# A change to a kernel

A Trainium2 kernel in Tile. Each change is traced through the code before it is run; then its result is given, and at the end why.

## The inputs

From the reference program:

~~~python
D_MODEL = 2048
BATCH = 1
SEQ = 128
DEPTH = 1
DEC_BATCH = 1
DEC_SEQ = 256
PAST_LEN = 128
GRID_W = 64
MLSTM_WIDTH = D_MODEL // 2
N_HEADS = 8
HEAD_DIM = MLSTM_WIDTH // N_HEADS
POOL_WIDTH = D_MODEL - MLSTM_WIDTH
POOL_WINDOWS = (2, 4, 8, 16)
N_POOL_GROUPS = len(POOL_WINDOWS)
POOL_GROUP_DIM = POOL_WIDTH // N_POOL_GROUPS
N_GATES = 4
PROJ_WIDTH = 4 * MLSTM_WIDTH + N_GATES * N_HEADS + POOL_WIDTH
D_FF = 4 * D_MODEL
CHUNK = 128
N_MOD = 6
EPS = 1e-6
kernel_name = "hymba_mlstm_pool_flow_step"
_drawn_inputs = setup_inputs
def setup_inputs(seed: int = 0) -> dict:
    key = jax.random.key(seed)
    ks = jax.random.split(key, 20)
    nrm = jax.random.normal
    f32 = jnp.float32
    x_prompt = nrm(ks[0], (BATCH, SEQ, D_MODEL), f32)
    x_sample = nrm(ks[1], (DEC_BATCH, DEC_SEQ, D_MODEL), f32)
    c = nrm(ks[2], (DEC_BATCH, D_MODEL), f32)
    state_C = 0.5 * nrm(ks[3], (DEC_BATCH, DEPTH, 2, N_HEADS, HEAD_DIM, HEAD_DIM), f32)
    state_n = 0.5 * nrm(ks[4], (DEC_BATCH, DEPTH, 2, N_HEADS, HEAD_DIM), f32)
    state_m = 0.5 * nrm(ks[5], (DEC_BATCH, DEPTH, 2, N_HEADS), f32)
    c_ctx = nrm(ks[6], (D_MODEL,), f32)
    w_in = nrm(ks[7], (DEPTH, D_MODEL, PROJ_WIDTH), f32) * D_MODEL ** -0.5
    ib = 0.1 * nrm(ks[8], (DEPTH, 2, N_HEADS), f32)
    fb = jnp.linspace(3.0, 6.0, N_HEADS, dtype=f32) + 0.1 * nrm(ks[9], (DEPTH, 2, N_HEADS), f32)
    gate_bias = jnp.stack([ib[:, 0], fb[:, 0], ib[:, 1], fb[:, 1]], axis=1)
    mlstm_norm_w = 1.0 + 0.1 * nrm(ks[10], (DEPTH, MLSTM_WIDTH), f32)
    pool_w = nrm(ks[11], (DEPTH, N_POOL_GROUPS, POOL_GROUP_DIM, POOL_GROUP_DIM), f32) * POOL_GROUP_DIM ** -0.5
    pool_scale = 1.0 + 0.1 * nrm(ks[12], (DEPTH, POOL_WIDTH), f32)
    w_out = nrm(ks[13], (DEPTH, MLSTM_WIDTH + POOL_WIDTH, D_MODEL), f32) * (MLSTM_WIDTH + POOL_WIDTH) ** -0.5
    ada_w = nrm(ks[14], (DEPTH, D_MODEL, N_MOD * D_MODEL), f32) * (0.5 * D_MODEL ** -0.5)
    ada_b = 0.02 * nrm(ks[15], (DEPTH, N_MOD * D_MODEL), f32)
    norm_w = 1.0 + 0.1 * nrm(ks[16], (DEPTH, 4, D_MODEL), f32)
    w1 = nrm(ks[17], (DEPTH, D_MODEL, D_FF), f32) * D_MODEL ** -0.5
    w2 = nrm(ks[18], (DEPTH, D_FF, D_MODEL), f32) * D_FF ** -0.5
    return {"x_prompt": x_prompt, "x_sample": x_sample, "c": c,
            "state_C": state_C, "state_n": state_n, "state_m": state_m,
            "c_ctx": c_ctx, "w_in": w_in, "gate_bias": gate_bias, "mlstm_norm_w": mlstm_norm_w,
            "pool_w": pool_w, "pool_scale": pool_scale, "w_out": w_out,
            "ada_w": ada_w, "ada_b": ada_b, "norm_w": norm_w, "w1": w1, "w2": w2}
def setup_inputs(seed=0):
    import zlib
    import numpy as np
    out = dict(_drawn_inputs(seed))
    spreads = {}
    factors = {'state_C': 5.431, 'state_n': 8.0, 'state_m': 8.0, 'mlstm_norm_w': 3.875}
    for name, (base, spread) in spreads.items():
        noise = np.random.default_rng([zlib.crc32(name.encode()), seed]).standard_normal(out[name].shape)
        drawn = base * np.exp(spread * noise) if base else spread * noise
        out[name] = __import__('jax').numpy.asarray(drawn.astype(out[name].dtype))
    for name, factor in factors.items():
        out[name] = (out[name] * factor).astype(out[name].dtype)
    return out
~~~

## The kernel

This version passes the check below. Parts that the changes do not touch are left out, as marked.

~~~python
from contextlib import ExitStack
import concourse.bass as bass
import concourse.tile as tile
from concourse import mybir
from concourse._compat import with_exitstack
F32 = mybir.dt.float32
F32R = mybir.dt.float32r
AF = mybir.ActivationFunctionType
ALU = mybir.AluOpType
AX = mybir.AxisListType
P = 128
D = 2048
KT = D // P
NTOK = 384
NH = 8
M = 1024
DFF = 8192
EPS = 1e-6
WINDOWS = (2, 4, 8, 16)
GROUPS = ((0, 128), (128, 384))
C_ID, C_ONE, C_SEL, C_U, C_NU, C_L, C_NL, C_PC, C_PL = 0, 1, 2, 3, 4, 5, 6, 7, 11
N_CST = 15
N_SLOT = 55
N_W = 4
N_ADA = 4
N_E = 1
XT_AT = 0
ADA_STEPS = (4, 0, 4, 0, 0)
X_ORDER = "tatatatattaatabata"
N_X = 4
RATE_GF = 0.4
RATE_GS = 0.25
S_FIRST, S_LAST, N_LAST = 1, 6, 2
LAG = 4
RATES = (1.5, 1.3, 1.3)
GATE_AT = 1, 6, 10
@with_exitstack
def hymba_kernel(
    ctx: ExitStack,
    tc: tile.TileContext,
    x_prompt, x_sample, c, state_C, state_n, state_m, c_ctx, w_in, gate_bias, mlstm_norm_w,
    pool_w, pool_scale, w_out, ada_w, ada_b, norm_w, w1, w2, consts,
    y_prompt, y_sample, new_C, new_n, new_m,
):
    nc = tc.nc
    w_in, w_out, w1, w2, ada_w = w_in[0], w_out[0], w1[0], w2[0], ada_w[0]
    const = ctx.enter_context(tc.tile_pool(name="const", bufs=1))
    wp = ctx.enter_context(tc.tile_pool(name="wp", bufs=3))
    slots = ctx.enter_context(tc.tile_pool(name="slots", bufs=N_SLOT))
    ada_scope = ExitStack()
    adap = ada_scope.enter_context(tc.tile_pool(name="adap", bufs=1, side="right"))
    psum = ctx.enter_context(tc.tile_pool(name="psum", bufs=8, space=bass.MemoryType.PSUM))
    dram = ctx.enter_context(tc.tile_pool(name="dram", bufs=1, space=bass.MemoryType.DRAM))
    def slot(name, dt=F32):
        return slots.tile([P, 386], dt, tag="t", name=name)
    def bank(name):
        return psum.tile([P, 512], F32, tag="ps", name=name)
    cst = const.tile([P, 3, P], F32, name="cst")
    cs_src = consts.rearrange("p (n q) -> p n q", q=P)
    ident = cst[:, C_ID, :]
    ones = cst[:, C_ONE, :]
    cc = const.tile([P, 2, 16], F32, name="cc")
    vp_scope, pre_scope = ExitStack(), ExitStack()
    vp = vp_scope.enter_context(tc.tile_pool(name="vp", bufs=1))
    pre = pre_scope.enter_context(tc.tile_pool(name="pre", bufs=1))
    prm = pre.tile([P, 2, P], F32, name="prm")
    masks = vp.tile([P, N_CST - 3, P], F32, name="masks")
    vsb = [vp.tile([P, NH, 129], F32, name=f"v{i}") for i in range(3)]
    gsb = vp.tile([P, 3, 32], F32, name="gsb")
    x_tok = [pre.tile([P, D], F32, tag=f"x{i}", name=f"xtok{i}") for i in range(3)]
# ... lines 71 to 79 left out
    gbias = const.tile([P, 32], F32, name="gbias")
    nc.gpsimd.dma_start(gbias, gate_bias[0].rearrange("g h -> (g h)").partition_broadcast(P))
    mprev = const.tile([40, 3], F32, name="mprev")
# ... lines 83 to 85 left out
    mhalf = const.tile([P, 8], F32, name="mhalf")
# ... lines 87 to 89 left out
    cT = adap.tile([P, 16, 38], F32, name="cT")
    nc.vector.memset(cT, 0.0)
    sg = const.tile([P, 2, 16], F32, name="sg")
# ... lines 93 to 97 left out
    prmT = const.tile([P, 176], F32, name="prmT")
# ... lines 99 to 102 left out
    def load_w(pieces, name, n=1024, after=(), later=None):
        raw = wp.tile([P, 1024], F32, tag="raw", name=f"raw_{name}", bufs=3)
        a = pieces[0][1].shape[1]
        rv = raw[:, 0:n].rearrange("p (a b) -> p a b", a=a)
        for off, src in pieces:
            load_w.ins = nc.sync.dma_start(rv[:, :, off:off + src.shape[2]], src).ins
        hi = wp.tile([P, 1024], F32R, tag="hi", name=f"hi_{name}", bufs=N_W)
        lo = wp.tile([P, 1024], F32R, tag="lo", name=f"lo_{name}", bufs=N_W)
        with ExitStack() as es:
            for ins in after:
                es.enter_context(tc.issue_after(ins))
            nc.scalar.activation(hi[:, 0:n], raw[:, 0:n], AF.Copy)
            low = lambda: nc.vector.tensor_tensor(lo[:, 0:n], raw[:, 0:n], hi[:, 0:n].bitcast(F32), op=ALU.subtract)
            if later is None:
                low()
            else:
                later.append(low)
        return (hi[:, 0:n].rearrange("p (a b) -> p a b", a=a), lo[:, 0:n].rearrange("p (a b) -> p a b", a=a))
    def mm3(ps, lh, ll, rh, rl, start, stop):
        nc.tensor.matmul(ps, lh, rh, start=start, stop=False)
        nc.tensor.matmul(ps, lh, rl, start=False, stop=False)
        mm3.ins = nc.tensor.matmul(ps, ll, rh, start=False, stop=stop).ins
    def wview(w):
        return w.rearrange("(k p) n -> p k n", p=P)
    class Feed:
        def __init__(self, gen, rate):
            self.gen, self.rate, self.due = gen, rate, 0.0
        def __call__(self):
            self.due += self.rate
            while self.due >= 1.0:
                self.due -= 1.0
                next(self.gen, None)
        def finish(self):
            for _ in self.gen:
                pass
    steps_done = []
    def gemm_T(w, cols, xs, n, evac, feeds=(), korder=(0, 1, 2, 3), name="g", hold=None):
        wv = wview(w)
        acc = {}
        for g, c0 in enumerate(cols):
            for o in range(2):
                acc[g, o] = bank(f"acc_{name}_{c0}_{o}")
        beside = hold or (lambda ki, g: steps_done[-LAG] if len(steps_done) >= LAG else ())
        for ki, kc in enumerate(korder):
            for g, c0 in enumerate(cols):
                hi, lo = load_w([(0, wv[:, 4 * kc:4 * kc + 4, c0:c0 + 256])], f"{name}_{c0}_{kc}", after=beside(ki, g))
                for k in range(4):
                    xh, xl = xs(4 * kc + k)
                    for o in range(2):
                        mm3(acc[g, o][:, 0:n], hi[:, k, o * P:(o + 1) * P], lo[:, k, o * P:(o + 1) * P],
                            xh[:, 0:n], xl[:, 0:n], ki == 0 and k == 0, ki == 3 and k == 3)
                steps_done.append([])
                for f in feeds:
                    f()
        for g, c0 in enumerate(cols):
            for o in range(2):
                evac(c0 // P + o, acc[g, o])
    def split_T(src, name, n=NTOK):
        hi, lo = slot(f"{name}h", F32R), slot(f"{name}l", F32R)
        nc.scalar.activation(hi[:, 0:n], src, AF.Copy)
        nc.vector.tensor_tensor(lo[:, 0:n], src, hi[:, 0:n].bitcast(F32), op=ALU.subtract)
        return hi, lo
    def rstd_cols(out, ss, n, scale):
        nc.vector.tensor_scalar(out, ss, scale, EPS, op0=ALU.mult, op1=ALU.add)
        nc.gpsimd.tensor_tensor(out, out, mhalf[:, 0:n], op=ALU.pow)
    def bcast_row(col, name, ps=None):
        dg = slot(f"dg_{name}")
        dgv = dg[:, 0:NTOK].rearrange("p (i t) -> p i t", t=P)
        nc.vector.tensor_tensor(dgv, ident.unsqueeze(1).to_broadcast([P, 3, P]), col.unsqueeze(2).to_broadcast([P, 3, P]), op=ALU.mult)
        ps = bank(f"bc_{name}") if ps is None else ps
        nc.tensor.matmul(ps[:, 0:NTOK], ones, dg[:, 0:NTOK], start=True, stop=True)
        return ps
    mod = const.tile([P, 6, KT, 2], F32, name="mod")
    aw = ada_w.rearrange("(p j) n -> p j n", j=16)
    def ada_gate(parts, raws):
        n = len(parts)
        ps = bank("ada_gate")
        for b, (i, k0, _) in enumerate(parts):
            j0 = 0
            while j0 < 16:
# ... lines 183 to 190 left out
                for j, slab in run:
                    g = j % 4
                    nc.tensor.matmul(ps[32 * g:32 * g + 32], cT[:, j, 6 - 2 * b:38 - 2 * b], slab,
                                     start=b == 0 and j < 4, stop=b == n - 1 and j >= 12)
                if b < n - 1 or j0 < 16:
                    yield
        yield from ada_rows(parts, ps)
    def ada_mat(parts, tags=("ada",), raws=None):
        n, nk = len(parts), parts[0][2]
        w, nj = nk * P, 8 // nk
        ps = bank(f"ada_{parts[0][0]}_{parts[0][1]}")
        for b, (i, k0, _) in enumerate(parts):
            c0 = i * D + k0 * P
            for j0 in range(0, 16, nj):
                tag = tags[b % len(tags)]
                raw = raws.pop(0) if raws else None
                if raw is None:
                    raw = (wp if tag == "lo" else adap).tile([P, nj, w], F32, tag=tag, name=f"ada_raw_{i}_{k0}_{j0}", bufs=N_W if tag == "lo" else N_ADA)
                    nc.sync.dma_start(raw, aw[:, j0:j0 + nj, c0:c0 + w])
                for a in range(nj):
                    j = j0 + a
                    g = j % 4
                    nc.tensor.matmul(ps[32 * g:32 * g + 32, 0:w], cT[:, j, 6 - 2 * b:38 - 2 * b], raw[:, a, :],
                                     start=b == 0 and j < 4, stop=b == n - 1 and j >= 12)
                if b < n - 1 or j0 + nj < 16:
                    yield
        yield from ada_rows(parts, ps)
    def ada_rows(parts, ps):
        n, nk = len(parts), parts[0][2]
        w = nk * P
        sb = adap.tile([P, 512], F32, tag="adasb", name=f"ada_sb_{parts[0][0]}_{parts[0][1]}", bufs=1)
        with tc.high_priority():
            nc.scalar.activation(sb[:, 0:w], ps[:, 0:w], AF.Copy)
        yield
        at = 256 if w <= 256 else 0
        for k in range(nk):
            nc.tensor.matmul(ps[:, at + 8 * k:at + 8 * k + 2 * n], sb[:, k * P:(k + 1) * P], cst[:, C_SEL, 0:2 * n], start=True, stop=True)
        for b, (i, k0, _) in enumerate(parts):
            ada_finish(i, k0, nk, ps[:, at:at + 8 * nk].rearrange("p (k r) -> p k r", r=8)[:, :, 2 * b:2 * b + 2])
        yield
    def ada_finish(i, k0, nk, ps):
        v = mod[:, i, k0:k0 + nk, :]
        nc.vector.tensor_tensor(
            v, ps,
            abias[:, i, k0:k0 + nk].unsqueeze(2).to_broadcast([P, nk, 2]), op=ALU.add)
        if i in (1, 4):
            w = nw[:, i // 2, k0:k0 + nk].unsqueeze(2).to_broadcast([P, nk, 2])
            nc.vector.scalar_tensor_tensor(v, v, 1.0, w, op0=ALU.add, op1=ALU.mult)
        elif i in (2, 5):
            w = nw[:, 1 if i == 2 else 3, k0:k0 + nk].unsqueeze(2).to_broadcast([P, nk, 2])
            nc.vector.tensor_tensor(v, v, w, op=ALU.mult)
    vec = {}
    def ada_vec(i, c, n):
        acc = vec["acc"].tile([P, 2, n], F32, tag="adaacc", name=f"ada_acc_{i}_{c}", bufs=1)
        c0, nj = i * D + c, vec["slab"] // n
        def load(t):
            raw = vec["pool"].tile([P, nj, n], F32, tag="ada", name=f"ada_raw_{i}_{c}_{t}", bufs=vec["bufs"])
            nc.sync.dma_start(raw, aw[:, nj * t:nj * t + nj, c0:c0 + n])
            return raw
        beside = vec.get("beside", {})
        raw = load(0)
        yield
        for t in range(16 // nj):
            if t in beside:
                next(beside[t], None)
            ahead = load(t + 1) if t < 16 // nj - 1 else None
            for a in range(nj):
                for g in range(2):
                    cj = sg[:, g, nj * t + a:nj * t + a + 1]
                    if t == 0 and a == 0:
                        nc.vector.tensor_scalar(acc[:, g, :], raw[:, a, :], cj, None, op0=ALU.mult)
                    else:
                        nc.vector.scalar_tensor_tensor(acc[:, g, :], raw[:, a, :], cj, acc[:, g, :], op0=ALU.mult, op1=ALU.add)
            raw = ahead
            if ahead is not None:
                yield
        yield
        w = n // 2
        nk = w // P
        if "end" in beside:
            next(beside["end"], None)
        ps = bank(f"adav_{i}_{c}")
        for h in range(2):
            for g in range(2):
                r = 32 * (2 * h + g)
                nc.tensor.matmul(ps[r:r + 32, 0:w], ones[:, 0:32], acc[:, g, h * w:(h + 1) * w], start=True, stop=True)
        sb = vec["pool"].tile([P, 512], F32, tag="adasb", name=f"adav_sb_{i}_{c}", bufs=1)
        nc.scalar.activation(sb[:, 0:w], ps[:, 0:w], AF.Copy)
        yield
        pf = bank(f"adaf_{i}_{c}")
        for k in range(nk):
            nc.tensor.matmul(pf[:, 4 * k:4 + 4 * k], sb[:, k * P:(k + 1) * P], ident[:, 0:P:32], start=True, stop=True)
        for h in range(2):
            ada_finish(i, c // P + nk * h, nk, pf[:, 0:4 * nk].rearrange("p (k r) -> p k r", r=4)[:, :, 2 * h:2 * h + 2])
        yield
    ksteps = [(k, 2) for k in range(0, KT, 2)]
    NS = len(ksteps)
    def first_ada():
        for k0, nk in ksteps:
            if k0 == 0:
                yield from ada_mat([(1, k0, nk)])
                yield from ada_mat([(0, k0, nk)], ("lo",))
            elif k0 == 2:
                yield from ada_mat([(0, k0, nk), (1, k0, nk)])
            else:
                yield from ada_eight(k0)
    def ada_eight(k0):
        ps = bank(f"ada_{k0}")
        raws = []
        for m in (3, 3, 2):
            for _ in range(m):
                i, j0 = divmod(4 * len(raws), 16)
                raw = (spare.pop(0) if len(raws) < 4 else
                       adap.tile([P, 4, 256], F32, tag="ada", name=f"ada_raw_{i}_{k0}_{j0}", bufs=N_ADA))
                if len(raws) < 4:
                    spare.append(raw)
                nc.sync.dma_start(raw, aw[:, j0:j0 + 4, i * D + k0 * P:i * D + k0 * P + 256])
                raws.append(raw)
            if m == 3:
                yield
        for b, i in enumerate((0, 1)):
            for j in range(16):
                g = j % 4
                nc.tensor.matmul(ps[32 * g:32 * g + 32, 0:256], cT[:, j, 6 - 2 * b:38 - 2 * b], raws[4 * i + j // 4][:, j % 4, :],
                                 start=b == 0 and j < 4, stop=b == 1 and j >= 12)
        yield from ada_rows([(0, k0, 2), (1, k0, 2)], ps)
    ada0 = first_ada()
    pp = bank("pp")
    nc.tensor.transpose(pp[:, 0:96], prm[0:96, 1, :], ident[0:96, 0:96])
    nc.tensor.transpose(pp[:, 96:176], prm[0:80, 0, :], ident[0:80, 0:80])
    nc.vector.tensor_copy(prmT[:, 80:176], pp[:, 0:96])
    nc.vector.tensor_copy(prmT[:, 0:80], pp[:, 96:176])
    ssq = const.tile([P, 3, 2], F32, name="ssq")
    junk = wp.tile([P, 1024], F32, tag="hi", name="junk", bufs=N_W)
    rx = const.tile([P, 3], F32, name="rx")
# ... lines 326 to 328 left out
    xT_dram = dram.tile([P, KT, NTOK], F32, name="xT_dram")
    xT = []
    rbc = pre.tile([P, NTOK], F32, name="rbc")
    ss = const.tile([P, 3], F32, name="ss")
    nc.vector.tensor_reduce(ss, ssq, axis=AX.X, op=ALU.add)
    rstd_cols(rx, ss, 3, 1.0 / D)
    xt_late = []
    def transpose_x(k, later=False):
        ps = bank(f"xt_{k}")
        for i in range(3):
            nc.tensor.transpose(ps[:, i * P:(i + 1) * P], x_tok[i][:, k * P:(k + 1) * P], ident)
        t = slot(f"xT{k}")
        xT.append(t)
        def copy():
            if k % 2:
                nc.scalar.activation(t[:, 0:NTOK], ps[:, 0:NTOK], AF.Copy)
            else:
                nc.vector.tensor_copy(t[:, 0:NTOK], ps[:, 0:NTOK])
        if later:
            xt_late.append(copy)
        else:
            copy()
    for op in X_ORDER:
        if op == "t":
            transpose_x(len(xT))
        elif op == "a":
            next(ada0)
        else:
            nc.vector.tensor_copy(rbc, bcast_row(rx, "rx")[:, 0:NTOK])
    h = []
    wv_in = wview(w_in)
    U0, V0 = 4 * M + 32, 2 * M
    u_sb = [pre.tile([P, D], F32, tag=f"x{i}", name=f"u{i}") for i in range(3)]
    spare = [t.rearrange("p (j c) -> p j c", c=256) for t in (*(t[:, M:] for t in u_sb), masks[:, 0:8].rearrange("p n q -> p (n q)"))]
    for i in range(3):
        nc.gpsimd.memset(vsb[i][:, :, 128:129], 1.0)
    chunks = [("u", 0, 512), ("u", 512, 512), ("v", 0, 3), ("v", 3, 3), ("v", 6, 2)]
    def make_h(s, between=None):
        ts = []
        for k in range(ksteps[s][0], sum(ksteps[s])):
            t, hi, lo = slot(f"hm{k}"), slot(f"hh{k}", F32R), slot(f"hl{k}", F32R)
            ts.append((k, t, hi, lo))
            for g, (a, b) in enumerate(GROUPS):
                nc.vector.scalar_tensor_tensor(t[:, a:b], xT[k][:, a:b], mod[:, 1, k, g:g + 1], rbc[:, a:b], op0=ALU.mult, op1=ALU.mult)
        if between is not None:
            between()
        for k, t, hi, lo in ts:
            for g, (a, b) in enumerate(GROUPS):
                i1 = nc.scalar.activation(hi[:, a:b], t[:, a:b], AF.Identity, bias=mod[:, 0, k, g:g + 1])
                i2 = nc.vector.scalar_tensor_tensor(lo[:, a:b], t[:, a:b], mod[:, 0, k, g:g + 1], hi[:, a:b].bitcast(F32), op0=ALU.add, op1=ALU.subtract)
            h.append((hi, lo))
        return i1.ins, i2.ins
    def load_chunk(s, ci, after=(), later=None):
        kind, c0, w = chunks[ci]
        ks = slice(ksteps[s][0], sum(ksteps[s]))
        if kind == "u":
            n, pieces = w, [(0, wv_in[:, ks, U0 + c0:U0 + c0 + w])]
        else:
            n, pieces = w * P, [(0, wv_in[:, ks, V0 + c0 * P:V0 + (c0 + w) * P])]
            if c0 == 6:
                pieces.append((n, wv_in[:, ks, 4 * M:4 * M + 32]))
                n += 32
        return load_w(pieces, f"{kind}_{c0}_{s}", ksteps[s][1] * n, after, later) + (n,)
    lo_later = []
    w_first = load_chunk(0, 0, later=lo_later)
    def shift_rows():
        for _ in range(2):
            transpose_x(len(xT), True)
        next(ada0)
        for _ in range(2):
            transpose_x(len(xT), True)
    h_ins = make_h(0, shift_rows)
    lo_later[0]()
    for copy in xt_late:
        copy()
    order.close()
    order2 = ExitStack()
    order2.enter_context(tc.manual_schedule(engines={mybir.EngineType.PE}))
    for s in range(NS):
        for ci, (kind, c0, w) in enumerate(chunks):
            k0, nk = ksteps[s]
            hi, lo, n = w_first if s == 0 and ci < 2 else load_chunk(s, ci, h_ins if s == 0 else ())
            if s == NS - 1 and ci == 4:
                with tc.issue_after(load_w.ins):
                    nc.sync.dma_start(masks, cs_src[:, 3:N_CST])
            acc = [bank(f"{kind}_{c0}_{s}_{i}") for i in range(3)]
            ways = ((0, 0), (1, 0), (0, 1))
            for ps in [ways[n:n + 1] for n in range(3)] if s == ci == 0 else [ways]:
                for k in range(nk):
                    for i in range(3):
                        for a, b in ps:
                            nc.tensor.matmul(acc[i][:, 0:n], h[k0 + k][a][:, i * P:(i + 1) * P], (hi, lo)[b][:, k, :],
                                             start=k == 0 and a + b == 0, stop=k == nk - 1 and b == 1)
                    if ci == 3 and k == 0:
                        next(ada0, None)
            if s == ci == 0:
                w_first = load_chunk(0, 1, h_ins)
            if s == 0 and ci == XT_AT:
                while len(xT) < KT:
                    transpose_x(len(xT))
            for _ in range((ADA_STEPS if s == 0 else (1, 1, 1, 0, 0))[ci]):
                next(ada0, None)
            if ci == 3 and s < NS - 1:
                make_h(s + 1)
            for i in range(3):
                if kind == "u":
                    dst, src = u_sb[i][:, c0:c0 + w], acc[i][:, 0:n]
                else:
                    dst, src = vsb[i][:, c0:c0 + w, 0:128], acc[i][:, 0:w * P].rearrange("p (h e) -> p h e", e=P)
                if s == 0:
                    nc.scalar.activation(dst, src, AF.Copy)
                else:
                    nc.vector.tensor_tensor(dst, src, dst, op=ALU.add)
                if kind == "v" and c0 == 6:
                    nc.vector.tensor_tensor(gsb[:, i, :], acc[i][:, w * P:n], gbias if s == 0 else gsb[:, i, :], op=ALU.add)
    order2.close()
    hx = lambda k: h[k]
    mix = [None] * KT
    def pooling():
        for gi in range(4):
            ph = []
            for ct in range(2):
                ps = bank(f"pool_{gi}_{ct}")
                for i in range(3):
                    c0 = gi * 256 + ct * P
                    nc.tensor.matmul(ps[:, i * P:(i + 1) * P], u_sb[i][:, c0:c0 + P], masks[:, (C_PC if i == 0 else C_PL) + gi - 3, :], start=True, stop=True)
                ph.append(split_T(ps[:, 0:NTOK], f"p{gi}{ct}"))
            hi, lo = load_w([(0, pool_w[0, gi].rearrange("(k p) n -> p k n", p=P))], f"pw{gi}", n=512)
            yield
            for dt_ in range(2):
                ps = bank(f"poolo_{gi}_{dt_}")
                for ct in range(2):
                    s = slice(dt_ * P, (dt_ + 1) * P)
                    mm3(ps[:, 0:NTOK], hi[:, ct, s], lo[:, ct, s], ph[ct][0][:, 0:NTOK], ph[ct][1][:, 0:NTOK], ct == 0, ct == 1)
# ... lines 463 to 469 left out
    acol = vp.tile([P, 3, 2, 8], F32, name="acol")
    ecol = vp.tile([P, 3, 8, 2], F32, name="ecol")
    gcol = vp.tile([P, 3, 2, 8], F32, name="gcol")
    glast = vp.tile([P, 40], F32, name="glast")
    nT = vp.tile([P, 16], F32, name="nT")
    mrow = vp.tile([104, 3, P], F32R, name="mrow")
    pick = vp.tile([104, 40], F32R, name="pick")
    def gates():
        lf = vp.tile([P, 3, 2, 8], F32, name="lf")
        lt = vp.tile([P, 3, 2, 8], F32, name="lt")
        n_in = vp.tile([16, P], F32, name="n_in")
# ... lines 481 to 494 left out
        yield
        ps_a, ps_b = bank("ps_a"), bank("ps_b")
        tri = ((C_U, C_NU), (C_L, C_NL))
        for i in range(3):
            cols = slice(i * P, (i + 1) * P)
            for part in range(3):
                for d in range(2):
                    r = slice(32 * d, 32 * d + 8)
                    if part == 0:
                        nc.tensor.matmul(ps_a[r, cols], gv[:, i, d, 0, :], ident, start=True, stop=False)
                    elif part == 1:
                        nc.tensor.matmul(ps_a[r, cols], lf[:, i, d, :], masks[:, tri[d][1] - 3, :], start=False, stop=True)
                    else:
                        nc.tensor.matmul(ps_b[r, cols], lf[:, i, d, :], masks[:, tri[d][0] - 3, :], start=True, stop=True)
        for d in range(2):
            r = slice(32 * d, 32 * d + 8)
            nc.vector.tensor_copy(aS[r], ps_a[r, 0:NTOK].rearrange("p (i t) -> p i t", t=P))
            nc.scalar.activation(bS[r], ps_b[r, 0:NTOK].rearrange("p (i t) -> p i t", t=P), AF.Copy)
        mnew = vp.tile([40, 1], F32, name="mnew")
# ... lines 514 to 532 left out
        gd = vp.tile([40, 40], F32, name="gd")
# ... lines 534 to 537 left out
        for src, dst in ((aS, acol), (bS, ecol), (gS, gcol)):
            ps = bank("ps_col")
            i0 = 1 if dst is gcol else 0
            for i in range(i0, 3):
                nc.tensor.transpose(ps[:, i * 40:(i + 1) * 40], src[0:40, i, :], ident[0:40, 0:40])
            pv = ps[:, 0:120].rearrange("p (i r) -> p i r", r=40)
            for d in range(2):
                out = dst[:, :, :, d] if dst is ecol else dst[:, i0:, d, :]
                nc.vector.tensor_copy(out, pv[:, i0:, 32 * d:32 * d + 8])
        ps = bank("ps_n0")
        nc.tensor.transpose(ps[:, 0:16], n_in, ident[0:16, 0:16])
        nc.tensor.matmul(ps[:, 16:56], ones[0:40, :], gd, start=True, stop=True)
        nc.vector.tensor_copy(nT, ps[:, 0:16])
        nc.vector.tensor_copy(glast, ps[:, 16:56])
        yield
    q_sb, k_sb = [None] * NH, [None] * NH
    QS = 128.0 ** -0.5
    nout = vp.tile([P, 2, 8], F32, name="nout")
    ssh = vp.tile([P, 3, 8], F32, name="ssh")
    rsh = vp.tile([P, 3, 8], F32, name="rsh")
    def evac_q(t, ps):
        s = slot(f"q{t}")
        nc.scalar.activation(s[:, 0:NTOK], ps[:, 0:NTOK], AF.Copy, scale=QS)
        q_sb[t] = s
    def evac_k(t, ps):
        s = slot(f"k{t}")
        nc.scalar.activation(s[:, 0:NTOK], ps[:, 0:NTOK], AF.Copy)
        k_sb[t - 8] = s
    def attention(hp):
        h0 = 2 * hp
        C0, C1, hss = {}, {}, {}
        e = att.tile([P, 2, 2, 3, P], F32, tag="e", name=f"e_{hp}", bufs=N_E)
        for d in range(2):
            t = att.tile([P, 2, 129], F32, tag="C", name=f"C0_{hp}_{d}", bufs=5)
# ... lines 572 to 574 left out
        ws4 = att.tile([P, 4, 2], F32, tag="ws", name=f"ws_{hp}")
        steps = ((0, 0), (0, 1), (1, 0), (2, 1))
        def decays(d, hl):
            ps = bank(f"mb_{hp}_{d}_{hl}")
            c = 32 * d + h0 + hl
            nc.tensor.matmul(ps[:, 0:NTOK].rearrange("p (i t) -> p i t", t=P), pick[:, c:c + 1].to_broadcast([104, P]), mrow, start=True, stop=True)
            for i in range(3):
                nc.scalar.activation(e[:, d, hl, i, :], ps[:, i * P:(i + 1) * P], AF.Exp, bias=acol[:, i, d, h0 + hl:h0 + hl + 1])
        for d in range(2):
            for hl in range(2):
                decays(d, hl)
        for n, (i, d) in enumerate(steps):
            nc.vector.tensor_copy(ws4[:, n], e[:, d, :, i, last[d]])
        for d in range(2):
# ... lines 589 to 592 left out
        def scores(i, sp):
            for hl in range(2):
                nc.tensor.matmul(sp[:, hl * P:(hl + 1) * P], k_sb[h0 + hl][:, i * P:(i + 1) * P], q_sb[h0 + hl][:, i * P:(i + 1) * P], start=True, stop=True)
        def keys(i, sp):
            for hl in range(2):
                nc.tensor.transpose(sp[:, hl * P:(hl + 1) * P], k_sb[h0 + hl][:, i * P:(i + 1) * P], ident)
        def weigh(i, sp):
            v = e[:, :, :, i, :]
            nc.vector.tensor_tensor(v, sp.rearrange("p (h t) -> p h t", t=P).unsqueeze(1).to_broadcast([P, 2, 2, P]), v, op=ALU.mult)
        def weighted(i, d, sp):
            ws = ws4[:, steps.index((i, d))]
            wk = att.tile([P, 2, P], F32, tag="wk", name=f"wk_{hp}_{i}_{d}", bufs=4)
            for hl in range(2):
                nc.scalar.activation(wk[:, hl, :], sp[:, hl * P:(hl + 1) * P], AF.Copy, scale=ws[:, hl:hl + 1])
            return wk
        def update(i, d, wk):
            out = att.tile([P, 2, 129], F32, tag="C", name=f"C1_{hp}_{i}_{d}", bufs=5)
            ps = bank(f"cu_{hp}_{i}_{d}")
            pv = ps[:, 0:258].rearrange("p (h e) -> p h e", e=129)
            for hl in range(2):
                nc.tensor.matmul(pv[:, hl, :], wk[:, hl, :], vsb[i][:, h0 + hl, :], start=True, stop=True)
            if i == 0:
                steps_done[-1].append(nc.scalar.activation(out, pv, AF.Copy).ins)
            else:
                for hl in range(2):
                    nc.vector.scalar_tensor_tensor(out[:, hl, :], C0[d][:, hl, :], glast[:, 32 * d + h0 + hl:32 * d + h0 + hl + 1], pv[:, hl, :], op0=ALU.mult, op1=ALU.add)
            return out
        def outputs(i):
            hs = att.tile([P, 2, P], F32, tag="hs", name=f"hs_{hp}_{i}", bufs=3)
            for hl in range(2):
                hd = h0 + hl
                ps = bank(f"num_{hp}_{i}_{hl}")
                num = ps[:, 0:260].rearrange("p (d e) -> p d e", e=130)[:, :, 0:129]
                for d in range(2):
                    nc.tensor.matmul(num[:, d], e[:, d, hl, i, :], vsb[i][:, hd, :], start=True, stop=True)
                if i > 0:
                    pi = bank(f"inter_{hp}_{i}_{hl}")
                    iv = pi[:, 0:260].rearrange("p (d e) -> p d e", e=130)[:, :, 0:129]
                    intra, num = num, att.tile([P, 2, 129], F32, tag="num", name=f"nsb_{hp}_{i}_{hl}", bufs=2)
                    for d in range(2):
                        cs = C0[d] if tokc[d][1] == i else C1[d]
                        nc.tensor.matmul(iv[:, d], q_sb[hd][:, i * P:(i + 1) * P], cs[:, hl, :], start=True, stop=True)
                    for d in range(2):
                        nc.scalar.activation(num[:, d], iv[:, d], AF.Copy, scale=gcol[:, i, d, hd:hd + 1])
                    nc.vector.tensor_tensor(num, num, intra, op=ALU.add)
                unread = (num if i > 0 else att.tile([P, 2, 129], F32, tag="num", name=f"sq_{hp}_{hl}", bufs=2))[:, 1, 0:128]
                dn = att.tile([P, 2], F32, tag="dn", name=f"dn_{hp}_{i}_{hl}", bufs=4)
# ... lines 640 to 647 left out
            hss[i] = hs
        s01, k01 = bank(f"s01_{hp}"), bank(f"k01_{hp}")
        scores(0, s01[:, 0:256])
        scores(1, s01[:, 256:512])
# ... lines 652 to 657 left out
        yield
        sk2 = bank(f"sk2_{hp}")
        scores(2, sk2[:, 0:256])
        keys(2, sk2[:, 256:512])
        wk21 = weighted(2, 1, sk2[:, 256:512])
        weigh(2, sk2[:, 0:256])
        yield
        for d, wk in enumerate((wk00, wk01)):
            o = update(0, d, wk)
            nc.gpsimd.dma_start(new_C[0, 0, d, h0:h0 + 2].rearrange("h k e -> k h e"), o[:, :, 0:128])
# ... lines 668 to 677 left out
        for hl in range(2):
            hd = h0 + hl
            ps = bank(f"hT_{hp}_{hl}")
            for i in range(3):
                nc.tensor.transpose(ps[:, i * P:(i + 1) * P], hss[i][:, hl, :], ident)
            mix[hd] = slot(f"hnT{hd}")
            steps_done[-1].append(nc.scalar.activation(mix[hd][:, 0:NTOK], ps[:, 0:NTOK], AF.Copy, scale=mw[:, hd:hd + 1]).ins)
        yield
    def mid_vec():
        for i, q in ((4, 0), (4, 1), (3, 0), (3, 1), (2, 0)):
            yield from ada_vec(i, 1024 * q, 1024)
    ada2 = Feed(mid_vec(), RATES[0])
    def qk(g, feeds):
        gemm_T(w_in, [g * 256], hx, NTOK, evac_q, feeds, name="q")
        gemm_T(w_in, [M + g * 256], hx, NTOK, evac_k, feeds, name="k")
    def store_xT():
        for k in range(KT):
            with tc.issue_after(load_w.ins):
                nc.sync.dma_start(xT_dram[:, k, :], xT[k][:, 0:NTOK])
            yield
    fxt = Feed(store_xT(), 3.0)
# ... lines 699 to 706 left out
    accp = acc_scope.enter_context(tc.tile_pool(name="accp", bufs=1, side="right", reuse_waits="tile"))
    vec.update(pool=adap, acc=accp, slab=1024, bufs=N_ADA)
    att = att_scope.enter_context(tc.tile_pool(name="att", bufs=2, reuse_waits="tile"))
    gslab = att.tile([P, 1, 512], F32, name="gslab", bufs=1)
# ... lines 711 to 713 left out
    for g in range(1, 4):
        fa.append(Feed(attention(g - 1), 1.0))
        qk(g, (*fa[-2:], ada2))
    ada2.rate = RATES[1]
    mixs = [None] * KT
    def evac_o(t, ps):
        hd = t - 24
        s = slot(f"sig{hd}")[:, 0:NTOK]
        nc.scalar.activation(s, ps[:, 0:NTOK], AF.Sigmoid)
        nc.vector.tensor_tensor(mix[hd][:, 0:NTOK], mix[hd][:, 0:NTOK], s, op=ALU.mult)
    def split_pool():
        for k in range(8, 16):
            mixs[k] = split_T(mix[k][:, 0:NTOK], f"mx{k}")
            mix[k] = None
            yield
    fa.append(Feed(attention(3), 1.0))
    fs = Feed(split_pool(), 1.0)
    for g in range(4):
        gemm_T(w_in, [3 * M + g * 256], hx, NTOK, evac_o, (*fa[2:], *((fs,) if g >= 2 else ()), ada2), name="o")
    fs.finish()
    ps = bank("ps_nout")
    nc.tensor.transpose(ps[0:16, 0:P], nout.rearrange("p d h -> p (d h)"), ident)
    n_o = vp.tile([16, P], F32, name="n_o")
# ... lines 737 to 742 left out
    mlp = ctx.enter_context(tc.tile_pool(name="mlp", bufs=2, reuse_waits="tile"))
    y = [mlp.tile([P, D], F32, name=f"y{i}", bufs=1) for i in range(3)]
    xb_scope = ExitStack()
    xbp = xb_scope.enter_context(tc.tile_pool(name="xbp", bufs=1, side="right", reuse_waits="tile"))
# ... lines 747 to 751 left out
    def accumulate_sq(src, acc, first, name):
        if first:
            nc.scalar.activation(acc[:, 0:NTOK], src, AF.Square)
        else:
            t = slot(f"sq_{name}")
            nc.scalar.activation(t[:, 0:NTOK], src, AF.Square)
            nc.vector.tensor_tensor(acc[:, 0:NTOK], acc[:, 0:NTOK], t[:, 0:NTOK], op=ALU.add)
    def evac_mo(t, ps):
        if t < KT - 2:
            accumulate_sq(ps[:, 0:NTOK], sqa, t == 0, f"mo{t}")
        else:
            sqs.append(slot(f"sq_mo{t}"))
            with tc.high_priority():
                nc.scalar.activation(sqs[-1][:, 0:NTOK], ps[:, 0:NTOK], AF.Square)
        mo[t] = ps
        for u in ((t,) if t < KT - 2 else () if t == KT - 2 else (KT - 2, KT - 1)):
            m = slot(f"mo{u}")
            nc.scalar.activation(m[:, 0:NTOK], mo[u][:, 0:NTOK], AF.Copy)
            mo[u] = m
    early = []
    for cols in ([0, 256], [512], [768], [1024], [1280], [1536], [1792]):
        if cols[0] in (768, 1024, 1280):
            for m in range(2):
                n = len(early)
                t = y[n // 2][:, 1024 * (n % 2):1024 * (n % 2) + 1024].rearrange("p (j c) -> p j c", c=256)
                nc.sync.dma_start(t, aw[:, 4 * (n % 4):4 * (n % 4) + 4, 5 * D + 256 * (n // 4):5 * D + 256 * (n // 4) + 256])
                early.append(t)
        gemm_T(w_out, cols, lambda k: mixs[k], NTOK, evac_mo, (ada2,), korder=(2, 3, 0, 1), name="wo")
    ada2.finish()
    for _ in mat:
        pass
    vec.pop("beside")
    def token_rstd_rows(accs, name, between=None):
        ps = bank(f"tr_{name}")
        na = len(accs)
        for n, acc in enumerate(accs):
            for i in range(3):
                token_rstd_rows.ins = nc.tensor.matmul(
                    ps[:, 496 + 3 * n + i:497 + 3 * n + i], acc[:, i * P:(i + 1) * P], ones[:, 0:1], start=True, stop=True).ins
        r = const.tile([P, 3], F32, name=f"r_{name}")
        if na == 1:
            rstd_cols(r, ps[:, 496:499], 3, 1.0 / D)
        else:
            nc.vector.tensor_reduce(r, ps[:, 496:496 + 3 * na].rearrange("p (n i) -> p i n", i=3), axis=AX.X, op=ALU.add)
            rstd_cols(r, r, 3, 1.0 / D)
        if between is not None:
            between()
        return bcast_row(r, name, ps)
    gf_dram = dram.tile([32, P], F32, name="gf_dram")
    def norm_h2():
        for k, (hi, lo) in enumerate(h2):
            t = mlp.tile([P, NTOK], F32, tag="z", name=f"h2n{k}", bufs=4)
            nc.vector.tensor_tensor(t, hi[:, 0:NTOK].bitcast(F32), lo[:, 0:NTOK].bitcast(F32), op=ALU.add)
            nc.vector.tensor_tensor(t, t, r2bc, op=ALU.mult)
            for g, (a, b) in enumerate(GROUPS):
                sh = mod[:, 3, k, g:g + 1]
                nc.scalar.activation(hi[:, a:b], t[:, a:b], AF.Identity, bias=sh)
                nc.vector.scalar_tensor_tensor(lo[:, a:b], t[:, a:b], sh, hi[:, a:b].bitcast(F32), op0=ALU.add, op1=ALU.subtract)
            yield
    z_even = []
    def evac_pair(t, ps):
        z = relu_first(t, ps) if t < 10 else mlp.tile([P, NTOK], F32, tag="z", name=f"z{t}", bufs=4)
# ... lines 814 to 816 left out
        if t % 2 == 0:
            z_even.append(z)
            return
        z0, s = z_even.pop(), mlp.tile([P, NTOK], F32, tag="z", name=f"s{t}", bufs=4)
# ... lines 821 to 826 left out
        else:
            s3, d = mlp.tile([P, NTOK], F32, tag="z", name=f"d{t}", bufs=4), slot(f"hd{t}", F32R)
# ... lines 829 to 837 left out
    def gate_f():
        yield from ada_mat([(5, 0, 2), (5, 2, 2)], raws=early)
        for q in (1, 2, 3):
            yield from ada_vec(5, 512 * q, 512)
            if q == 1:
                vec["half"] = True
                while vec["half"]:
                    yield
        ps = bank("gfT")
        t = slot("gfT")[0:32, 0:P]
        nc.tensor.transpose(ps[0:32, 0:P], mod[:, 5].rearrange("p k g -> p (k g)"), ident)
# ... lines 849 to 852 left out
    for k in range(KT):
        xr.append(slot(f"xTr{k}"))
        nc.gpsimd.dma_start(xr[k][:, 0:NTOK], xT_dram[:, k, :])
    gfg = gate_f()
    def fill():
        with tc.issue_after(token_rstd_rows.ins):
            for _ in range(4):
                next(gfg)
    with tc.manual_schedule(engines={mybir.EngineType.PE}):
        r1bc = token_rstd_rows([sqa, sqs[0], sqs[1]], "r1", fill)
# ... lines 863 to 865 left out
    x1_dram = dram.tile([3, 4, 32, D], F32, name="x1_dram")
    x1_blk = x1_dram.rearrange("i q t c -> t (i q) c")
    def make_h2(k):
        if k < KT - N_X:
            hi, lo = slot(f"h2h{k}", F32R), slot(f"h2l{k}", F32R)
        else:
            hi, lo = (mlp.tile([P, 386], F32R, name=f"h2{c}{k}", bufs=1) for c in "hl")
        m = mo[k]
        for g, (a, b) in enumerate(GROUPS):
            nc.vector.scalar_tensor_tensor(m[:, a:b], m[:, a:b], mod[:, 2, k, g:g + 1], r1bc[:, a:b], op0=ALU.mult, op1=ALU.mult)
        nc.vector.tensor_tensor(m[:, 0:NTOK], xr[k][:, 0:NTOK], m[:, 0:NTOK], op=ALU.add)
# ... lines 877 to 884 left out
    def hx2(k):
        while len(h2) <= k:
            make_h2(len(h2))
        return h2[k]
    def square_x1(k, eng):
        if k == 0:
            nc.scalar.activation(sqb[:, 0:NTOK], mo[k][:, 0:NTOK], AF.Square)
            return
        t = slot(f"sq_x1{k}")
        nc.scalar.activation(t[:, 0:NTOK], mo[k][:, 0:NTOK], AF.Square)
        eng.tensor_tensor(sqb[:, 0:NTOK], sqb[:, 0:NTOK], t[:, 0:NTOK], op=ALU.add)
    def store_x1():
        for k in range(KT):
            t = xbp.tile([P, NTOK], F32, tag="x1b", name=f"x1b{k}", bufs=2)
            nc.vector.transpose(t, mo[k][:, 0:NTOK])
            for b in range(4):
                c0 = k * P + 32 * b
                nc.gpsimd.dma_start(x1_blk[:, :, c0:c0 + 32], t[32 * b:32 * b + 32, :].rearrange("p (s c) -> p s c", c=32))
            mo[k] = None
            yield
    hid = {}
    r2bc = const.tile([P, NTOK], F32, name="r2bc")
    def relu_first(t, ps):
        z = mlp.tile([P, NTOK], F32, tag="z", name=f"z{t}", bufs=4)
        bz = mlp.tile([P, 2], F32, tag="bz", name=f"bz{t}")
        nc.vector.tensor_copy(bz, ps[:, 384:386])
        nc.vector.tensor_tensor(z, ps[:, 0:NTOK], r2bc, op=ALU.mult)
        for g, (a, b) in enumerate(GROUPS):
            nc.scalar.activation(z[:, a:b], z[:, a:b], AF.Relu, bias=bz[:, g:g + 1])
        return z
    def evac_hid(t, ps):
        z = relu_first(t, ps)
        nc.vector.tensor_tensor(z, z, z, op=ALU.mult)
        hid[t] = split_T(z, f"hid{t}")
    w2v = wview(w2)
    def mlp_mm(acc, k, t, xh, xl, hi, lo, ch):
        s = slice(t * P, (t + 1) * P)
        nc.tensor.matmul(acc, xh[:, s], hi, start=k == 8 * ch, stop=False)
        nc.tensor.matmul(acc, xh[:, s], lo, start=False, stop=False)
        nc.tensor.matmul(acc, xl[:, s], hi, start=False, stop=k == 8 * ch + 7)
# ... lines 925 to 966 left out
    def gate_late():
        while True:
            with tc.issue_after(late[0]):
                if next(gfg, "end") == "end":
                    return
            yield
# ... lines 973 to 978 left out
    def load_tail():
        for a, b in pieces:
            for g in range(2):
                gf[g, a] = slot(f"gf{g}_{a}")
                nc.gpsimd.dma_start(
                    gf[g, a][:, 0:b - a].rearrange("p (k c) -> p k c", c=P),
                    gf_dram.rearrange("(k g) c -> g k c", g=2)[g, a // P:b // P].partition_broadcast(P))
        for i in range(3):
            for a, b in pieces:
                x1t[i, a] = slot(f"x1t{i}_{a}")
                nc.gpsimd.dma_start(x1t[i, a][:, 0:b - a], x1_dram[i].rearrange("q t c -> (q t) c")[:, a:b])
    ssy = mlp.tile([P, 3, 5], F32, name="ssy", bufs=1)
    ry = mlp.tile([P, 3], F32, name="ry", bufs=1)
    def done(i, a, b, side=iter(())):
        jk = vec["pool"].tile([P, 512], F32, tag="adasb", name=f"jky{i}_{a}")
        n = a // 512 + (a % 512 > 0)
        nc.scalar.activation(jk[:, 0:b - a], y[i][:, a:b], AF.Square, accum_out=ssy[:, i, n:n + 1])
        next(side, None)
        for c, d in pieces:
            lo, hi = max(a, c), min(b, d)
            if lo < hi:
                nc.vector.tensor_tensor(y[i][:, lo:hi], y[i][:, lo:hi], gf[min(i, 1), c][:, lo - c:hi - c], op=ALU.mult)
    def norm_y(i, n):
        r = ry[:, i:i + 1]
        nc.vector.tensor_reduce(r, ssy[:, i, 0:n], axis=AX.X, op=ALU.add)
        rstd_cols(r, r, 1, 1.0 / D)
    def residual(i):
        dst = y_prompt[0] if i == 0 else y_sample[0, (i - 1) * P:i * P]
        for n, (a, b) in enumerate(pieces):
            nc.vector.scalar_tensor_tensor(y[i][:, a:b], y[i][:, a:b], ry[:, i:i + 1], x1t[i, a][:, 0:b - a], op0=ALU.mult, op1=ALU.add)
            (nc.sync if n % 2 else nc.scalar).dma_start(dst[:, a:b], y[i][:, a:b])
            yield
# ... lines 1011 to 1031 left out
        for _ in side:
            pass
    def mlp_seven(ch, n, strp, r16, r7, feeds=()):
        k0, c0, first = 8 * ch, 512 * n, ch == S_FIRST
        raws = {}
        for m, (r, c) in enumerate(((0, 0), (1, 0), (1, 1), (0, 1))):
            pool, tag = ((wp, "raw"), (strp, "raw2"))[m % 2]
            raws[r, c] = pool.tile([P, 1024], F32, tag=tag, name=f"w2_{ch}_{n}_{r}{c}", bufs=3 - m % 2)
# ... lines 1040 to 1043 left out
        def split(raw, name):
            hi = wp.tile([P, 1024], F32R, tag="hi", name=f"hi_{ch}_{n}_{name}", bufs=N_W)
            lo = wp.tile([P, 1024], F32R, tag="lo", name=f"lo_{ch}_{n}_{name}", bufs=N_W)
            nc.scalar.activation(hi, raw, AF.Copy)
            nc.vector.tensor_tensor(lo, raw, hi.bitcast(F32), op=ALU.subtract)
            return hi, lo
        def product(m, half, row, tok, w, start=True, stop=True, js=range(4)):
            acc = banks[m][:, 256 * half:256 * half + 256]
            for j in js:
# ... lines 1053 to 1064 left out
        def add(dst, m, half=None):
            src = banks[m] if half is None else banks[m][:, 256 * half:256 * half + 256]
            nc.vector.tensor_tensor(dst, src, dst, op=ALU.add)
# ... lines 1068 to 1104 left out
    def seven_done(n, r16, r7):
        tt = nc.vector.tensor_tensor
        ys = [y[i][:, 512 * n:512 * n + 512] for i in range(3)]
        r1, r6, v = r16[:, n, 0:256], r16[:, n, 256:], r7[:, n]
        tt(ys[1][:, 0:256], ys[1][:, 0:256], r1, op=ALU.add)
        tt(r6, r6, r1, op=ALU.add)
        tt(v, v, r6, op=ALU.add)
        tt(r6, r6, ys[2][:, 256:], op=ALU.add)
        tt(ys[1][:, 256:], ys[1][:, 256:], r6, op=ALU.add)
        y2 = ys[2].rearrange("p (a q) -> p a q", a=2)
        tt(y2, y2, v.unsqueeze(1).to_broadcast([P, 2, 256]), op=ALU.add)
    def w1_group(g, feeds=(), n=NTOK):
        gemm_T(w1, [grp(g)], hx2, n, evac_pair, feeds, name="w1")
    for ch in range(8):
# ... lines 1119 to 1124 left out
        elif ch <= S_LAST:
            if ch == S_FIRST:
# ... lines 1127 to 1132 left out
                strp = str_scope.enter_context(tc.tile_pool(name="strp", bufs=1, side="right", reuse_waits="tile"))
                vec.update(pool=strp, acc=strp, slab=512, bufs=3, half=False)
                ff.rate = RATE_GS
                r16, r7 = strp.tile([P, 4, 512], F32, name="r16"), strp.tile([P, 4, 256], F32, name="r7")
# ... lines 1137 to 1150 left out
            def done_late():
                for n in range(N_LAST):
                    seven_done(n, r16, r7)
                    yield
                    for i in range(3):
                        done(i, 512 * n, 512 * n + 512)
                        yield
# ... lines 1158 to 1184 left out
_INS = ['x_prompt', 'x_sample', 'c', 'state_C', 'state_n', 'state_m', 'c_ctx', 'w_in', 'gate_bias', 'mlstm_norm_w',
        'pool_w', 'pool_scale', 'w_out', 'ada_w', 'ada_b', 'norm_w', 'w1', 'w2', 'consts']
_OUTS = [((1, 128, 2048), 'float32'), ((1, 256, 2048), 'float32'), ((1, 1, 2, 8, 128, 128), 'float32'),
         ((1, 1, 2, 8, 128), 'float32'), ((1, 1, 2, 8), 'float32')]
def kernel(**inputs):
# ... lines 1190 to 1197 left out
    for name in _INS:
        a = _np.ascontiguousarray(inputs[name])
        arrays[f"in_{name}_dram"] = a
        args.append(nc.dram_tensor(f"in_{name}_dram", a.shape, _mybir.dt.from_np(a.dtype), kind="ExternalInput").ap())
    for i, (shape, dtype) in enumerate(_OUTS):
        dt = _mybir.dt.from_np(_np.dtype(dtype))
        args.append(nc.dram_tensor(f"out_{i}_dram", shape, dt, kind="ExternalOutput").ap())
# ... lines 1205 to 1209 left out
~~~

## The check

Each version is built for the chip and then run in the instruction-level simulator with its race detector on. The run must end, and the outputs must be finite and agree with the reference within bounds. A version can fail by a data race, a semaphore race, a deadlock, NaN or inf, wrong values, a read of memory that it has not written, or a refusal by the build. The simulator fills memory that was never written with NaN and refuses most reads of bytes that still belong to an earlier tile. Tile gives a tile its slot at its first write; tiles of one tag take their slots in the order in which the code first writes them, while other ready work may be reordered; a deadlock over slots is found when the kernel is built.

## Change 1, to the kernel above

~~~diff
--- before.py
+++ after.py
@@ -24,9 +24,8 @@
 N_W = 4
 N_ADA = 4
 N_E = 1
-XT_AT = 0
-ADA_STEPS = (4, 0, 4, 0, 0)
-X_ORDER = "tatatatattaatabata"
+ADA_STEPS = (3, 2, 3, 0, 0)
+X_ORDER = "ttatatabata"
 N_X = 4
 RATE_GF = 0.4
 RATE_GS = 0.25
@@ -288,8 +287,9 @@
     def first_ada():
         for k0, nk in ksteps:
             if k0 == 0:
-                yield from ada_mat([(1, k0, nk)])
-                yield from ada_mat([(0, k0, nk)], ("lo",))
+                for k in range(nk):
+                    yield from ada_mat([(1, k, 1)])
+                    yield from ada_mat([(0, k, 1)], ("lo",))
             elif k0 == 2:
                 yield from ada_mat([(0, k0, nk), (1, k0, nk)])
             else:
@@ -363,9 +363,9 @@
     for i in range(3):
         nc.gpsimd.memset(vsb[i][:, :, 128:129], 1.0)
     chunks = [("u", 0, 512), ("u", 512, 512), ("v", 0, 3), ("v", 3, 3), ("v", 6, 2)]
-    def make_h(s, between=None):
+    def make_h(ks, between=None):
         ts = []
-        for k in range(ksteps[s][0], sum(ksteps[s])):
+        for k in ks:
             t, hi, lo = slot(f"hm{k}"), slot(f"hh{k}", F32R), slot(f"hl{k}", F32R)
             ts.append((k, t, hi, lo))
             for g, (a, b) in enumerate(GROUPS):
@@ -389,47 +389,60 @@
                 pieces.append((n, wv_in[:, ks, 4 * M:4 * M + 32]))
                 n += 32
         return load_w(pieces, f"{kind}_{c0}_{s}", ksteps[s][1] * n, after, later) + (n,)
+    def shift_rows(before, behind, later):
+        for _ in range(before):
+            transpose_x(len(xT), later)
+        next(ada0)
+        for _ in range(behind):
+            transpose_x(len(xT), later)
+    def chunk_mm(acc, n, w, k0, ks, nk, by_way):
+        ways = ((0, 0), (1, 0), (0, 1))
+        for ps in [ways[m:m + 1] for m in range(3)] if by_way else [ways]:
+            for k in ks:
+                for i in range(3):
+                    for a, b in ps:
+                        nc.tensor.matmul(acc[i][:, 0:n], h[k0 + k][a][:, i * P:(i + 1) * P], w[b][:, k, :],
+                                         start=k == 0 and a + b == 0, stop=k == nk - 1 and b == 1)
+                yield
     lo_later = []
-    w_first = load_chunk(0, 0, later=lo_later)
-    def shift_rows():
-        for _ in range(2):
-            transpose_x(len(xT), True)
-        next(ada0)
-        for _ in range(2):
-            transpose_x(len(xT), True)
-    h_ins = make_h(0, shift_rows)
+    w_first = [load_chunk(0, 0, later=lo_later)]
+    h_ins = make_h([0], lambda: shift_rows(1, 1, True))
     lo_later[0]()
     for copy in xt_late:
         copy()
     order.close()
     order2 = ExitStack()
     order2.enter_context(tc.manual_schedule(engines={mybir.EngineType.PE}))
+    w_first.append(load_chunk(0, 1, h_ins))
+    acc_first = []
+    for ci in range(2):
+        kind, c0, w = chunks[ci]
+        acc_first.append([bank(f"{kind}_{c0}_0_{i}") for i in range(3)])
+        for _ in chunk_mm(acc_first[ci], w, w_first[ci], 0, [0], 2, True):
+            pass
+        for _ in range(2 if ci == 0 else 3):
+            next(ada0)
+        if ci:
+            h_ins = make_h([1], lambda: shift_rows(3, 2, False))
     for s in range(NS):
         for ci, (kind, c0, w) in enumerate(chunks):
             k0, nk = ksteps[s]
-            hi, lo, n = w_first if s == 0 and ci < 2 else load_chunk(s, ci, h_ins if s == 0 else ())
+            early = s == 0 and ci < 2
+            hi, lo, n = w_first[ci] if early else load_chunk(s, ci, h_ins if s == 0 else ())
             if s == NS - 1 and ci == 4:
                 with tc.issue_after(load_w.ins):
                     nc.sync.dma_start(masks, cs_src[:, 3:N_CST])
-            acc = [bank(f"{kind}_{c0}_{s}_{i}") for i in range(3)]
-            ways = ((0, 0), (1, 0), (0, 1))
-            for ps in [ways[n:n + 1] for n in range(3)] if s == ci == 0 else [ways]:
-                for k in range(nk):
-                    for i in range(3):
-                        for a, b in ps:
-                            nc.tensor.matmul(acc[i][:, 0:n], h[k0 + k][a][:, i * P:(i + 1) * P], (hi, lo)[b][:, k, :],
-                                             start=k == 0 and a + b == 0, stop=k == nk - 1 and b == 1)
-                    if ci == 3 and k == 0:
-                        next(ada0, None)
-            if s == ci == 0:
-                w_first = load_chunk(0, 1, h_ins)
-            if s == 0 and ci == XT_AT:
+            acc = acc_first[ci] if early else [bank(f"{kind}_{c0}_{s}_{i}") for i in range(3)]
+            for k, _ in enumerate(chunk_mm(acc, n, (hi, lo), k0, [1] if early else range(nk), nk, early)):
+                if ci == 3 and k == 0:
+                    next(ada0, None)
+            if s == 0 and ci == 1:
                 while len(xT) < KT:
                     transpose_x(len(xT))
             for _ in range((ADA_STEPS if s == 0 else (1, 1, 1, 0, 0))[ci]):
                 next(ada0, None)
             if ci == 3 and s < NS - 1:
-                make_h(s + 1)
+                make_h(range(ksteps[s + 1][0], sum(ksteps[s + 1])))
             for i in range(3):
                 if kind == "u":
                     dst, src = u_sb[i][:, c0:c0 + w], acc[i][:, 0:n]
~~~

### Trace

1. Hunks in order.
 - Constants: `XT_AT` goes, `ADA_STEPS` becomes (3, 2, 3, 0, 0), `X_ORDER` becomes "ttatatabata".
 - `first_ada`: the k0 = 0 step becomes four `ada_mat` calls of nk = 1 (tags "ada" and "lo" in turn).
 - `make_h` takes a list of k instead of a step number.
 - New `shift_rows(before, behind, later)` and generator `chunk_mm`. `w_first` becomes a list; `acc_first` holds 2 × 3 PSUM banks opened before the main loop with only k = 0 accumulated.
 - Main loop: the two early chunks add k = 1; the remaining transposes of x move from ci = 0 to ci = 1; the `make_h` call gets a range.

2. Shapes of the narrow `ada_mat`. With nk = 1: w = 128, nj = 8, raw `[P, 8, 128]` = 1024 floats. With nk = 2 it was 4 × 256 = 1024 floats, so tags "ada" and "lo" keep their size. j0 runs 0, 8. Start is at j < 4 and stop at j >= 12, once per 32-row group over 0:128. In `ada_rows`, `at` = 256, the product writes columns 256:258 and `ada_finish` reads `[:, :, 0:2]` of 256:264, only written columns. Each group starts on its own 32 partitions, and the Trainium skill's PSUM page gives the start flag's clearing per bank and quadrant, so the four groups do not clear each other. The later 128-partition product with start=True clears only bits, after the ACT copy that feeds it has read the sums. Closed.

3. Yields of the narrow call: one after j0 = 0, none after j0 = 8, then two in `ada_rows`: three nexts per call, twelve for k0 = 0. Scale of row 0 is finished at next 3, shift of row 0 at 6, scale of row 1 at 9, shift of row 1 at 12.
 `X_ORDER` has five t, five a, one b. The b comes after next 3, so `rbc` is written before `make_h`. `make_h([0])` reads `mod[:, 1, 0]` (next 3). Inside it `shift_rows(1, 1, True)` runs next 6 before the `bias=mod[:, 0, 0, g:g+1]` read. Then 2 nexts (7, 8) and 3 nexts (9, 10, 11). `make_h([1])` reads `mod[:, 1, 1]` (next 9), then `shift_rows(3, 2, False)` runs next 12 before `mod[:, 0, 1]` is read. Every modulation value is written before its reader in program order.

4. Later nexts. `ada_mat([(0, 2, 2), (1, 2, 2)])`: b = 0 yields four times, b = 1 three times, rows twice: nine. Supplied: 3 + 2 + 3, plus one at ci = 3 after k = 0: nine, then `make_h(range(2, 4))`. That is exact. From s = 1, `ada_eight` has 2 + 2 = 4 yields against 1 + 1 + 1 + 1. For s = 6 the last pair (14, 15) is finished and s = 7 gets `None`. Closed.

5. Count of x rows: 5 from `X_ORDER`, 2 in the first shift (7), 5 in the second (12), then 12..15 by the `while`. `make_h([0])` and `([1])` read `xT[0]` and `xT[1]`, both copied at once. The two `later` rows are 5 and 6, copied by the `xt_late` loop before anyone reads them. Closed.

6. `chunk_mm` flags. Early, ks = [0], nk = 2: the first way has start=True for each of three banks, the other two ways False; no stop, since k is not 1. In the main loop ks = [1]: start False throughout, stop at b = 1. Indices: `h[0 + 0]`, then `h[0 + 1]`; `h` is appended in the order 0, 1. `w[b]` takes entry 0 or 1 of (hi, lo, n). n passed early is w = 512, the chunk width. Other banks' starts between the halves do not touch these six. For later chunks the order k, i, way is that of the old code, and `enumerate` gives k = 0 at the first yield.

7. Do the PSUM banks suffice? PE is held to program order. Late rows 5 and 6 hold two banks until their copies, already written. Early acc 0 takes 3, the row-1 scale bank 1, early acc 1 takes 3: seven, after the late copies free theirs. Next 9 frees the scale bank; next 10 takes one for the shift. That leaves one bank for rows 7..9, each copied and freed in turn. Next 12 frees another for rows 10, 11. At main ci = 0, next 13 opens the k0 = 2 bank: seven again.
 Would a strict rotation matter? In the passing code the k0 = 2 bank stays open from ci = 0 to ci = 3 with nine acc banks opened between, which rotation could not serve; slots therefore come from whatever is free.

8. Tags hi, lo and raw. First writes on lo: two ada raws, w_first[0], w_first[1], two ada raws (next 10, 11), chunks 2, 3. The fifth needs the first, read by PE long before. The seventh and eighth each need one free slot: the ada raws of next 10 and 11 are read earlier in PE order, w_first[0].lo is last read at main ci = 0 and w_first[1].lo at ci = 1. The hi tag holds junk plus three by chunk 2. No cycle.

9. A harder question: `u_sb[i]` and `x_tok[i]` share tag `x{i}` in `pre` with bufs=1. The evacuation of acc 0, `nc.scalar.activation(dst, src, AF.Copy)` into `u_sb`, is now written before rows 12..15 are transposed from `x_tok`; with `XT_AT = 0` it came after. Is there a deadlock or an overwrite?
 `u_sb` gets its slot only once `x_tok` is released, and the release depends on all accessors, so rows 12..15 must finish first; no overwrite follows. On PE, between main ci = 0 and those transposes stand next 13..15 (ada raws with own slots) and the k = 1 matmuls of acc 1, already holding its banks. Transposes need a bank: acc 0 (3), acc 1 (3), ada (1) leave one. Row 12 takes it, DVE copies it, row 13 is copied by ACT, and so on.
 ACT must not be stuck behind the blocked evacuation: `order2` fixes only `mybir.EngineType.PE`, so a ready ACT copy may pass one without a slot. Row 15 done, `x_tok` is released, the evacuations run, and banks for ci = 2 come free. It resolves with one bank to spare.

10. Does anything else use `u_sb` sooner? `spare` holds `u_sb[:, M:]`, first loaded by `ada_eight` at s = 1, after the evacuations. Chunks write only columns 0:1024. Names: `early` is a flag here and is rebound to `[]` before `gate_f` reads it; `XT_AT` has no remaining printed use. The 55-slot tag sees the same 16 xT, 48 hm/hh/hl and one dg tiles, hm tiles being released after use.

11. The hidden start of `order` and the removed lines around it are unseen; the section it covers ends before step 9's evacuation. Within it the new program order satisfies each dependency (step 3).

12. Weighing: no count, flag or index fails. The riskiest new access is the `u_sb` evacuation written ahead of the last `x_tok` reads; it closes on the PE-only `order2` and the one free bank for rows 12..15. If that were wrong, a slot deadlock at build would be the failure. The forecast is a pass.

Verdict before the run: it passes the check (chance of passing: 77 in 100).

### Result

The version passed the check. It also gave the right result on a Trainium2 chip.

## Why change 1 passed

A near version deadlocked:

~~~text
DeadlockException: Deadlock detected!
Tile xt_8_350 (needed by I-351, InstMatmult from kernel.py::339) is waiting for a slot of tag 'ps' of pool 'psum' (bufs=8); all of that tag's slots are held by ada_0_1_317, u_0_0_0_267, u_0_0_1_268, u_0_0_2_269, u_512_0_0_302, u_512_0_1_303, u_512_0_2_304, xt_7_345.
Tile ada_raw_1_2_0_451 (needed by I-452, InstDMACopy from kernel.py::208) is waiting for a slot of tag 'ada' of pool 'adap' (bufs=4); all of that tag's slots are held by ada_raw_0_2_0_391, ada_raw_0_2_12_445, ada_raw_0_2_4_397, ada_raw_0_2_8_403.
[cut]
~~~

From that version to this one:

~~~diff
--- before.py
+++ after.py
@@ -390,10 +390,10 @@
                 n += 32
         return load_w(pieces, f"{kind}_{c0}_{s}", ksteps[s][1] * n, after, later) + (n,)
-    def shift_rows(before, behind):
+    def shift_rows(before, behind, later):
         for _ in range(before):
-            transpose_x(len(xT), True)
+            transpose_x(len(xT), later)
         next(ada0)
         for _ in range(behind):
-            transpose_x(len(xT), True)
+            transpose_x(len(xT), later)
     def chunk_mm(acc, n, w, k0, ks, nk, by_way):
         ways = ((0, 0), (1, 0), (0, 1))
@@ -407,9 +407,8 @@
     lo_later = []
     w_first = [load_chunk(0, 0, later=lo_later)]
-    h_ins = make_h([0], lambda: shift_rows(1, 1))
+    h_ins = make_h([0], lambda: shift_rows(1, 1, True))
     lo_later[0]()
     for copy in xt_late:
         copy()
-    del xt_late[:]
     order.close()
     order2 = ExitStack()
@@ -425,7 +424,5 @@
             next(ada0)
         if ci:
-            h_ins = make_h([1], lambda: shift_rows(3, 2))
-            for copy in xt_late:
-                copy()
+            h_ins = make_h([1], lambda: shift_rows(3, 2, False))
     for s in range(NS):
         for ci, (kind, c0, w) in enumerate(chunks):
~~~

The easiest place to break is `make_h([1], lambda: shift_rows(3, 2, False))`. PE is held to program order, and seven of the eight `ps` banks are taken: three for each early chunk and one for the row-1 shift. Rows 7, 8 and 9 must pass through the last bank before `next(ada0)` finishes that shift.

With `later` False, `transpose_x` runs `copy()` at once. Each copy into `xT{k}` is written before the row-1 `hi` activation, so the bank empties and the next transpose follows.

The near version always passed True and ran the copies after `make_h([1])`. Its message shows `xt_8_350` waiting while `ada_0_1_317`, six `u_` banks and `xt_7_345` hold all eight.

Bank xt_7 was likely stuck through tag "t". Tiles of a tag are first written in code order (the check's rule). The postponed copy's first write of `xT7` came after those of `hh1` and `hl1`. These need `mod[:, 0, 1]`, whose last matmul stands behind xt_8 on PE. The message gives the banks; this link through tag "t" comes from the code. The queued `ada_raw` wait is likely a consequence.

The first call may keep True: rows 5 and 6 with one ada bank fill only three of eight.

The trace in hindsight. The forecast was right. Step 7 decided it: seven banks held, one left for rows 7 to 9, "each copied and freed in turn". The message confirms that count of seven plus one. Step 7 did not say why the copies can run, namely that `later` is False and so each `xT` write precedes that of `hh1`. Step 12 ranked the `u_sb` evacuation as riskier; the pass settles that the build resolves it, along with the one-bank passage of rows 12 to 15 in step 9. Step 11 rested on the left-out opening of `order`.

To carry over. When transposes are moved under a fixed PE order with nearly all PSUM banks held, check that each evacuating copy is written before any same-tag first write that depends on later PE work. Count the free banks at that point.
